# A change to a kernel

A Trainium2 kernel in raw Bass. Each change is traced through the code before it is run; then its result is given, and at the end why.

## The inputs

From the reference program:

~~~python
D_MODEL = 1024
BATCH = 1
SEQ = 1024
DEPTH = 1
GRID_W = 64
CTX_LEN = 256
EPS = 1e-6
NEG_INF = -1e30
ROPE_THETA = 10000.0
N_BRANCH = 3
BRANCH_WIDTH = 512
GDN_HEADS = 4
GDN_DK = 128
GDN_DV = 128
GDN_CHUNK = 64
GDN_CONV = 4
SWA_Q_HEADS = 8
SWA_KV_HEADS = 2
SWA_GROUP = SWA_Q_HEADS // SWA_KV_HEADS
SWA_HEAD_DIM = 64
SWA_WINDOW = 128
SWA_BLOCK = 128
LRU_WIDTH = 512
LRU_BLOCKS = 8
LRU_CONV = 4
LRU_C = 8.0
N_EXPERTS = 16
EXPERT_HIDDEN = 2048
EC_CAPACITY = 2
IN_SIZES = (GDN_HEADS * GDN_DK, GDN_HEADS * GDN_DK, GDN_HEADS * GDN_DV, GDN_HEADS * GDN_DV,
            2 * GDN_HEADS, 2 * GDN_HEADS,
            SWA_Q_HEADS * SWA_HEAD_DIM, SWA_KV_HEADS * SWA_HEAD_DIM, SWA_KV_HEADS * SWA_HEAD_DIM,
            LRU_WIDTH, LRU_WIDTH,
            N_BRANCH * D_MODEL)
IN_SPLITS = tuple(sum(IN_SIZES[:i + 1]) for i in range(len(IN_SIZES) - 1))
D_IN = sum(IN_SIZES)
kernel_name = 'hybrid_gdn_swa_rglru_ecmoe_prefix_dit'
F32 = jnp.float32
~~~

The reference program's inputs, by name, type and shape:

~~~text
x: float32 [1, 1024, 1024]
c: float32 [1, 1024]
ctx: float32 [1, 256, 1024]
c_ctx: float32 [1024]
w_ada: float32 [1, 1024, 6144]
b_ada: float32 [1, 6144]
norm1_g: float32 [1, 1024]
norm2_g: float32 [1, 1024]
w_in: float32 [1, 1024, 6928]
gdn_conv_w: float32 [1, 4, 1536]
gdn_a_log: float32 [1, 2, 4]
gdn_dt_bias: float32 [1, 2, 4]
gdn_onorm_g: float32 [1, 128]
swa_qnorm_g: float32 [1, 64]
swa_knorm_g: float32 [1, 64]
swa_sink: float32 [1, 8]
lru_conv_w: float32 [1, 4, 512]
lru_conv_b: float32 [1, 512]
lru_gate_w: float32 [1, 2, 2, 8, 64, 64]
lru_gate_b: float32 [1, 2, 2, 512]
lru_lambda: float32 [1, 2, 512]
w_branch: float32 [1, 3, 512, 1024]
w_out: float32 [1, 1024, 1024]
w_router: float32 [1, 1024, 16]
w_exp_gate: float32 [1, 16, 1024, 2048]
w_exp_up: float32 [1, 16, 1024, 2048]
w_exp_down: float32 [1, 16, 2048, 1024]
~~~

## The kernel

This version passes the check below. Parts that the changes do not touch are left out, as marked.

~~~python
from contextlib import ExitStack
import concourse.bass as bass
from concourse import mybir
from concourse.alu_op_type import AluOpType as ALU
ACT = mybir.ActivationFunctionType
F32 = mybir.dt.float32
U32 = mybir.dt.uint32
AX = mybir.AxisListType.X
P = 128
D = 1024
KD = D // P
SEQ, CTX = 1024, 256
CT, XT = CTX // P, SEQ // P
NT = CT + XT
TOK = CTX + SEQ
EPS = 1e-6
BIG = 1e30
GH, GC = 4, 64
W5 = 512
C5 = W5 // P
SH, SKV, HD = 8, 2, 64
NQK = SH + SKV
KEYS = 3 * P + CTX
NE, EH = 16, 2048
CAP = 2 * SEQ // NE
Q0, Z0, AB0, S0, XR0, Y0, G0 = 0, 1536, 2048, 2064, 2832, 3344, 3856
# ... lines 27 to 31 left out
    at, out = 0, {}
# ... lines 33 to 42 left out
        self.nc, self.io, self.ctx = nc, io, ctx
        self.ps = ctx.enter_context(nc.psum_tensor("ps", [P, 8, 512], F32))
# ... lines 45 to 49 left out
        self.hT = None
    def keep(self, name, shape, dt=F32):
        return self.ctx.enter_context(self.nc.sbuf_tensor(name, shape, dt))
    def sem(self, name):
        self.sems.append(self.nc.alloc_semaphore(name=name))
        return self.sems[-1]
# ... lines 56 to 72 left out
def adaln(core):
    nc, io, ps = core.nc, core.io, core.ps
    GW = 512
    NG = 6 * D // GW
    RING = 3
    s_par, s_ld, s_silu = core.sem("ada_params"), [core.sem(f"ada_w{i}") for i in range(RING)], core.sem("ada_silu")
    s_mm, s_ev, s_sc = core.sem("ada_mm"), core.sem("ada_evac"), core.sem("ada_scale")
# ... lines 80 to 85 left out
        block = ctx.enter_context(nc.Block())
        def load(sp, g, slot):
            sp.dma_start(w[:, slot], w_view[:, :, bass.ts(g, GW)]).then_inc(s_ld[slot], 16)
        @block.sync
        def _(sp):
            sp.dma_start(core.col[:], io["col"]).then_inc(s_par, 16)
            sp.dma_start(core.con[:], io["con"]).then_inc(s_par, 16)
            sp.dma_start(core.row[:], io["row"]).then_inc(s_par, 16)
            for slot in range(RING):
                load(sp, slot, slot)
            with sp.Fori(1, NG // RING) as i:
                for slot in range(RING):
                    sp.wait_ge(s_mm, RING * (i - 1) + slot + 1)
                    load(sp, RING * i + slot, slot)
        @block.scalar
        def _(act):
            act.wait_ge(s_par, 48)
            nc.scalar.activation(sc[:], cc, ACT.Silu).then_inc(s_silu, 1)
        @block.tensor
        def _(pe):
            pe.wait_ge(s_silu, 1)
            with pe.Fori(0, NG // RING) as i:
                for slot in range(RING):
                    pe.wait_ge(s_ld[slot], 16 * i + 16)
                    pe.wait_ge(s_ev, RING * i) if slot == 0 else None
                    for n in range(GW // P):
                        for k in range(KD):
                            mm = nc.tensor.matmul(ps[:, slot, 2 * n:2 * n + 2], w[:, slot, k, n * P:(n + 1) * P],
                                                  sc[:, k, :], start=(k == 0), stop=(k == KD - 1))
                    mm.then_inc(s_mm, 1)
# ... lines 116 to 132 left out
def norm1(core):
    nc, io, ps = core.nc, core.io, core.ps
    hT = core.hT
# ... lines 136 to 140 left out
    with ExitStack() as ctx:
# ... lines 142 to 146 left out
        block = ctx.enter_context(nc.Block())
# ... lines 148 to 153 left out
        def _(sp):
            def body(i, _, peeled):
                for j in range(2):
                    if not peeled:
                        sp.wait_ge(s_xn, 2 * (i - 1) + j + 1)
                    sp.dma_start(x[:, j, :], x_view[2 * i + j]).then_inc(s_ld[j], 16)
            rounds(sp, body)
        @block.scalar
        def _(act):
            def body(i, x_tiles, peeled):
# ... lines 164 to 182 left out
        def _(dve):
            def body(i, x_tiles, peeled):
# ... lines 185 to 205 left out
        def _(pe):
            def body(i, _, peeled):
                for j in range(2):
                    t = 2 * i + j
                    pe.wait_ge(s_xn, t + 1)
                    if not peeled:
                        pe.wait_ge(s_ea, 2 * (i - 1) + j + 1)
                        pe.wait_ge(s_ed, 2 * (i - 1) + j + 1)
                    for k in range(KD):
                        tr = nc.tensor.transpose(ps[:, 2 * j + k // H, (k % H) * P:(k % H + 1) * P],
                                                 xn[:, j, k * P:(k + 1) * P], ident)
                    tr.then_inc(s_tr, 1)
            rounds(pe, body)
class Serial:
    def __init__(self, eng, sem, base=0):
        self.eng, self.sem, self.base, self.n = eng, sem, base, 0
# ... lines 222 to 238 left out
    sp.dma_start(dst, core.io["w_in"].rearrange("(k p) n -> p k n", p=P)[:, :, col:col + width]).then_inc(sem, 16)
# ... lines 240 to 243 left out
def lru(core):
    nc, io, ps, hT = core.nc, core.io, core.ps, core.hT
    gy = core.branch[2]
    s_w = [core.sem(f"lru_w{i}") for i in range(2)]
    s_lgw, s_pad = core.sem("lru_gate_weights"), core.sem("lru_padding")
    s_mm, s_xr, s_gy = core.sem("lru_projected"), core.sem("lru_xr_kept"), core.sem("lru_gelu_kept")
# ... lines 250 to 254 left out
    with ExitStack() as ctx:
        def sb(name, shape):
            return ctx.enter_context(nc.sbuf_tensor(name, shape, F32))
# ... lines 258 to 262 left out
        R, I, T, S = (sb("lru_" + n, [P, 2, TOK]) for n in "RITS")
        iu = sb("lru_iu", [P, TOK])
        block = ctx.enter_context(nc.Block())
# ... lines 266 to 272 left out
        def _(sp):
            load_w_in(core, sp, w[:, 0], XR0, W5, s_w[0])
            load_w_in(core, sp, w[:, 1], Y0, W5, s_w[1])
            sp.dma_start(lgw[:].rearrange("p d g c n -> p (d g c n)"), io["lgw"]).then_inc(s_lgw, 16)
        @block.gpsimd
        def _(pool):
            nc.gpsimd.memset(xr[:, :, 0:2], 0.0)
            nc.gpsimd.memset(xr[:, :, 2 + CTX:5 + CTX], 0.0)
            nc.gpsimd.memset(xr[:, :, PADDED - 1:PADDED], 0.0).then_inc(s_pad, 1)
            for n, (c, d) in enumerate(UNITS):
                pool.wait_ge(s_ri, n + 1)
                pool.wait_ge(s_u, c + 1)
                if n:
                    pool.wait_ge(s_unit, n)
                for a, (at, num, _) in zip(u_of(c), ((0, CTX, 0), (CTX, SEQ, 0))):
                    op = nc.gpsimd.tensor_tensor(iu[:, at:at + num], I[:, d, at:at + num], a, ALU.mult)
                op.then_inc(s_iu, 1)
# ... lines 290 to 399 left out
PADK = P + SEQ + P
KEYCOLS = PADK + CTX
def swa_project(core, qT, kT, V):
    nc, io, ps, hT = core.nc, core.io, core.ps, core.hT
    flat = ps[:].rearrange("p b n -> p (b n)")
    s_w, s_zero, s_con = core.sem("swa_w"), core.sem("swa_zeroed"), core.sem("swa_tables")
    s_mm, s_v, s_sq, s_ss, s_rt, s_dve, s_rd = (core.sem("swap_" + n) for n in
                                          ("projected", "v_kept", "squares", "means", "roots", "dve_steps", "banks_read"))
    s_g, s_pp, s_rope, s_tr, s_ev = (core.sem("swap_" + n) for n in ("gained", "pool_products", "rotated", "transposed", "evacuated"))
    with ExitStack() as ctx:
        def sb(name, shape):
            return ctx.enter_context(nc.sbuf_tensor(name, shape, F32))
# ... lines 412 to 417 left out
        block = ctx.enter_context(nc.Block())
# ... lines 419 to 422 left out
        def heads(tile):
            return slice(NQ, NQK) if tile < CT else slice(0, NQK)
        def bank(tile):
            o = 1024 * (tile % 2)
            return flat[:, o:o + 768]
        @block.sync
        def _(sp):
            sp.dma_start(core.swa_con[:], io["swa_con"]).then_inc(s_con, 16)
            load_w_in(core, sp, w[:], S0, 768, s_w)
            sp.wait_ge(s_con, 16)
# ... lines 433 to 480 left out
        def _(act):
            def keep(n):
                act.wait_ge(s_tr, n + 1)
                o = 2048 + 1024 * (n % 2)
                if n >= CT:
                    nc.scalar.copy(qT[:, :, (n - CT) * P:(n - CT + 1) * P],
                                   flat[:, o:o + 512].rearrange("p (g q) -> p g q", g=4))
                at = PADK + n * P if n < CT else P + (n - CT) * P
                nc.scalar.copy(kT[:, at:at + P], flat[:, o + 512:o + 640]).then_inc(s_ev, 1)
# ... lines 490 to 540 left out
def swa_attend(core, qT, kT, V):
    nc, io, ps = core.nc, core.io, core.ps
# ... lines 543 to 547 left out
    with ExitStack() as ctx:
        def sb(name, shape):
            return ctx.enter_context(nc.sbuf_tensor(name, shape, F32))
        S = sb("swa_S", [P, 2, KEYS])
        pr = sb("swa_P", [P, 2, KEYS])
        PT = sb("swa_PT", [P, 2, 5, 4, P])
        sc = sb("swa_cols", [P, 2, 8])
        block = ctx.enter_context(nc.Block())
        mask = core.a("smask").rearrange("p (m s) -> p m s", m=3)
        sink = core.r("sink")
        JOBS = [(n, kv, g) for n in range(XT) for kv in range(SKV) for g in range(4)]
# ... lines 559 to 599 left out
        def _(dve):
# ... lines 601 to 611 left out
            for m, (n, kv, g) in enumerate(JOBS):
                b, o = m % 2, 1024 * (m % 2)
                kind = 0 if n == 0 else 2 if n == XT - 1 else 1
                slot = 2 * g + kv
# ... lines 616 to 627 left out
        def _(act):
# ... lines 629 to 636 left out
            for m, (n, kv, g) in enumerate(JOBS):
                b, slot = m % 2, 2 * g + kv
# ... lines 639 to 646 left out
def swa(core):
    core.branch[1] = core.keep("branch_swa", [P, C5, SEQ])
    with ExitStack() as ctx:
        def sb(name, shape):
            return ctx.enter_context(core.nc.sbuf_tensor(name, shape, F32))
        core.swa_con = sb("swa_tables_sb", [P, PSWA_N])
# ... lines 653 to 655 left out
class Gdn:
    def __init__(self, core, ctx):
        def sb(name, shape):
            return ctx.enter_context(core.nc.sbuf_tensor(name, shape, F32))
# ... lines 660 to 662 left out
def gdn_project(core, G):
    nc, io, ps, hT = core.nc, core.io, core.ps, core.hT
    flat = ps[:].rearrange("p b n -> p (b n)")
    GW = 256
    CH = 3 * C5
    s_w = [core.sem(f"gdn_w{i}") for i in range(2)]
    names = ("padded", "projected", "raw_kept", "conv", "silu", "by_tokens", "squares", "means", "roots", "dve_steps",
             "tok_kept", "turned_back", "turned_kept")
    s_pad, s_mm, s_raw, s_cv, s_si, s_tt, s_sq, s_ss, s_rt, s_dve, s_tk, s_tb, s_tbk = (core.sem("gdnp_" + n) for n in names)
    with ExitStack() as ctx:
        def sb(name, shape):
            return ctx.enter_context(nc.sbuf_tensor(name, shape, F32))
# ... lines 675 to 681 left out
        block = ctx.enter_context(nc.Block())
# ... lines 683 to 692 left out
        def _(sp):
            for n in range(CH * P // GW):
                if n >= 2:
                    sp.wait_ge(s_mm, 2 * (n - 1))
                load_w_in(core, sp, w[:, n % 2], Q0 + n * GW, GW, s_w[n % 2])
        @block.gpsimd
        def _(pool):
            for b in range(2):
                nc.gpsimd.memset(raw[:, b, 0:2], 0.0)
                nc.gpsimd.memset(raw[:, b, 2 + CTX:5 + CTX], 0.0)
                nc.gpsimd.memset(raw[:, b, PADDED - 1:PADDED], 0.0).then_inc(s_pad, 1)
# ... lines 704 to 803 left out
def gdn_gates(core, G):
    nc, io, ps, hT = core.nc, core.io, core.ps, core.hT
    s_w, s_ab, s_dve, s_x, s_z, s_be, s_g, s_sum, s_gb, s_e = (core.sem("gdng_" + n) for n in (
        "w", "projected", "dve_steps", "shifted", "exp", "beta", "decay", "summed", "sums_kept", "exps"))
    with ExitStack() as ctx:
        def sb(name, shape):
            return ctx.enter_context(nc.sbuf_tensor(name, shape, F32))
        w = sb("gdn_w_ab", [P, KD, 16])
        x, z, t1, t2, acc, ea = (sb("gdn_sp_" + n, [P, NT, 8]) for n in ("x", "z", "s", "q", "acc", "ea"))
        block = ctx.enter_context(nc.Block())
# ... lines 814 to 817 left out
        def _(sp):
            load_w_in(core, sp, w[:], AB0, 16, s_w)
        @block.tensor
        def _(pe):
            pe.wait_ge(s_w, 16)
            for t in range(NT):
                for k in range(KD):
                    mm = nc.tensor.matmul(ab[:, t, :], hT[:, k, t * P:(t + 1) * P], w[:, k, :],
                                          start=(k == 0), stop=(k == KD - 1))
            mm.then_inc(s_ab, 1)
            pe.wait_ge(s_g, 1)
            for d in range(2):
                nc.tensor.matmul(sums[:, :, 4 * d:4 * d + 4], core.k("tri128")[:, d * P:(d + 1) * P],
                                 G.g[:, :, 4 * d:4 * d + 4], start=True, stop=True)
            nc.tensor.matmul(total, core.k("blk"), G.g[:], start=True, stop=True).then_inc(s_sum, 1)
        @block.scalar
        def _(act):
            act.wait_ge(s_ab, 1)
            nc.scalar.activation(G.beta[:], ab[:, :, 8:16], ACT.Sigmoid).then_inc(s_be, 1)
            act.wait_ge(s_x, 1)
            nc.scalar.activation(z[:], x[:], ACT.Abs).then_inc(s_z, 1)
            act.wait_ge(s_z, 1)
            nc.scalar.activation(z[:], z[:], ACT.Exp, scale=-1.0).then_inc(s_z, 1)
            nc.scalar.activation(ea[:, 0, :], core.r("alog"), ACT.Exp).then_inc(s_z, 1)
            act.wait_ge(s_gb, 2)
            nc.scalar.activation(t1[:], G.gb[:], ACT.Exp).then_inc(s_e, 1)
            nc.scalar.activation(G.el[:], t2[:], ACT.Exp).then_inc(s_e, 1)
        @block.vector
        def _(dve):
# ... lines 847 to 855 left out
            dve.wait_ge(s_sum, 1)
            v.tensor_copy(G.gb[:], sums).then_inc(s_gb, 1)
            dve.wait_ge(s_gb, 1)
            v.tensor_tensor(t2[:], total, G.gb[:], ALU.subtract).then_inc(s_gb, 1)
            dve.wait_ge(s_e, 2)
# ... lines 861 to 867 stand in the diff
                 PT=LEVELS - 1, Pk=LEVELS - 1, X=LEVELS, powers=LEVELS, scaled=1, qe="latent", uw=1, w_kept=1, u_kept=1,
# ... lines 869 to 882 stand in the diff
        ident, ones = core.k("ident"), core.k("ones")
        tri, md, mdt, strict = (core.k(n).rearrange("p (d j) -> p d j", d=2) for n in ("tri", "md", "mdt", "strict"))
        HALF = [slice(0, GC), slice(GC, P)]
        def tile_of(s, d):
            return s if d == 0 else (CT - 1 - s if s < CT else NT + CT - 1 - s)
        def chunk(d, i):
            return i if d == 0 else 1 - i
        def wide(a):
            return a.unsqueeze(1).broadcast_to([P, GH, GC])
        def cols(a, t, d, n):
            return a[:, t, 4 * d:4 * d + 4].unsqueeze(2).broadcast_to([P, GH, n])
        def bank(d, b):
            return ps[:, 4 * d + b, :]
        def heads(a):
# ... lines 897 to 906 stand in the diff
                if s:
# ... lines 908 to 913 stand in the diff
                for c in BOTH:
                    t0 = t * P + GC * c
                    for hd in range(GH):
                        k = G.kT[:, hd, t0:t0 + GC]
                        mm = mmul(bank(d, 0)[HALF[c], 256 + GC * hd:256 + GC * hd + GC], k, k, start=True, stop=True)
                        if s >= CT:
                            mm = mmul(bank(d, 2)[HALF[c], GC * hd:GC * hd + GC], k, G.qT[:, hd, t0 - CTX:t0 - CTX + GC],
                                      start=True, stop=True)
                mm.then_inc(q["grams"], 1)
            def turn_A(s, d):
# ... lines 924 to 927 left out
                for c in BOTH:
                    for hd in range(GH):
                        mm = mmul(bank(d, 2)[HALF[c], GC * hd:GC * hd + GC], Pw[d][HALF[c], hd, :],
                                  ident[HALF[c], HALF[c]], start=True, stop=True)
                mm.then_inc(q["A_turned"], 1)
            def power(s, d, lev):
                q = S[d]
                if lev:
                    pe.wait_ge(q["Pk"], (LEVELS - 1) * s + lev)
                if lev < LEVELS - 1:
# ... lines 938 to 945 stand in the diff
                        if lev < LEVELS - 1:
                            mm = mmul(bank(d, 0)[HALF[c], at], XP[d][HALF[c], hd, 1, :], Pm, start=True, stop=True)
# ... lines 948 to 954 stand in the diff
                pe.wait_ge(q["X"], LEVELS * (s + 1))
                pe.wait_ge(q["scaled"], s + 1)
                pe.wait_ge(q["exp_rows"], s + 1)
                for c in BOTH:
# ... lines 959 to 965 stand in the diff
                if i == 0:
                    pe.wait_ge(q["w_kept"], s + 1)
                pe.wait_ge(q["state_kept"], 1 + 2 * s + i)
                for hd in range(GH):
                    mm = mmul(bank(d, 0)[HALF[c], P * hd:P * hd + P], wT[d][:, hd, HALF[c]], St[d][:, hd, :],
                              start=True, stop=True)
                mm.then_inc(q["ws"], 1)
            def scan_out(s, d, i):
                q, c = S[d], chunk(d, i)
# ... lines 975 to 977 left out
                for hd in range(GH):
                    mm = mmul(bank(d, 1)[:, P * hd:P * hd + P], ke[d][HALF[c], hd, :], vn[d][HALF[c], hd, :],
                              start=True, stop=True)
                mm.then_inc(q["state"], 1)
                if s >= CT:
                    if i == 0:
                        pe.wait_ge(q["qe"], s - CT + 1)
# ... lines 985 to 1009 stand in the diff
            step = Serial(dve, s_dve)
            def make_rows(s, d):
                if s:
                    dve.wait_ge(S[d]["grams"], s)
                v.tensor_tensor(rows[d][:], wide(tri[:, d, :]), cols(G.g, tile_of(s, d), d, GC), ALU.mult)                    .then_inc(S[d]["rows"], 1)
            def make_diffs(s, d):
                q, t = S[d], tile_of(s, d)
# ... lines 1017 to 1022 left out
            def make_A(s, d):
                q = S[d]
                dve.wait_ge(q["beta_mask"], s + 1)
                if s:
                    dve.wait_ge(q["powers"], LEVELS * s)
                v.tensor_tensor(Pw[d][:], heads(bank(d, 0)[:, 256:512]), bm[d][:], ALU.mult).then_inc(q["A"], 1)
                if s >= CT:
                    dve.wait_ge(q["exp_DT"], s - CT + 1)
                    v.tensor_tensor(QKD[d][:], heads(bank(d, 2)[:, 0:256]), DT[d][:], ALU.mult).then_inc(q["qkd"], 1)
            def first_X(s, d):
                q = S[d]
                dve.wait_ge(q["PT"], (LEVELS - 1) * s + 1)
                if s:
                    dve.wait_ge(q["uw"], s)
                v.scalar_tensor_tensor(XP[d][:, :, 0, :], XP[d][:, :, 1, :], -1.0, wide(core.k("ident64")),
                                       ALU.mult, ALU.add).then_inc(q["X"], 1)
            def next_X(s, d, lev):
# ... lines 1040 to 1047 stand in the diff
            def new_v(s, d, i):
                q, h = S[d], HALF[chunk(d, i)]
                dve.wait_ge(q["ws"], 2 * s + i + 1)
                dve.wait_ge(q["u_kept"], s + 1)
                v.tensor_tensor(flat(vn[d][h]), flat(u[d][h]), bank(d, 0)[h, :], ALU.subtract).then_inc(q["v_new"], 1)
            def new_state(s, d, i):
                q, c, t = S[d], chunk(d, i), tile_of(s, d)
                last = GC - 1 if d == 0 else 0
# ... lines 1056 to 1059 left out
                for hd in range(GH):
                    op = v.scalar_tensor_tensor(St[d][:, hd, :], St[d][:, hd, :], E[d][:, c, hd, last:last + 1],
                                                bank(d, 1)[:, P * hd:P * hd + P], ALU.mult, ALU.add)
                op.then_inc(q["state_kept"], 1)
                if s >= CT:
                    other = NT + CT - 1 - s
# ... lines 1066 to 1072 stand in the diff
                v.memset(St[d][:], 0.0).then_inc(S[d]["state_kept"], 1)
            for s in range(NT):
                for d in BOTH:
                    make_rows(s, d)
                for d in BOTH:
                    make_diffs(s, d)
                for d in BOTH:
# ... lines 1080 to 1093 left out
        def _(act):
            def exps(s, d):
                q = S[d]
                act.wait_ge(q["diffs"], s + 1)
                nc.scalar.activation(D[d][:], D[d][:], ACT.Exp, scale=-1.0).then_inc(q["exp_D"], 1)
# ... lines 1099 to 1102 left out
                if s > CT:
                    act.wait_ge(q["qe"], s - CT)
                nc.scalar.activation(E[d][:].rearrange("p c h j -> p (c h j)"), bank(d, 1), ACT.Exp).then_inc(q["exp_rows"], 1)
            def keep_PT(s, d, lev):
# ... lines 1107 to 1109 left out
                else:
                    act.wait_ge(q["powers"], LEVELS * s + lev)
                    if lev == 1:
                        act.wait_ge(q["X"], LEVELS * s + 1)
                nc.scalar.copy(XP[d][:, :, 1, :], heads(bank(d, 2)[:, 0:256])).then_inc(q["PT"], 1)
            def keep_P(s, d, lev):
                q = S[d]
                act.wait_ge(q["powers"], LEVELS * s + lev)
                nc.scalar.copy(Pw[d][:], heads(bank(d, 0)[:, 0:256])).then_inc(q["Pk"], 1)
# ... lines 1119 to 1137 stand in the diff
            tri_full = core.k("tri128").rearrange("p (d c j) -> p d c j", d=2, c=2)
            for s in range(NT):
                for d in BOTH:
                    q, t = S[d], tile_of(s, d)
                    if s:
                        pool.wait_ge(q["grams"], s)
                    for c in BOTH:
                        op = g.tensor_tensor(rows_full[d][:, c], wide(tri_full[:, d, c]), cols(G.g, t, d, GC), ALU.mult)
# ... lines 1146 to 1148 left out
                    g.tensor_tensor(bm[d][:], wide(strict[:, d, :]), cols(G.beta, t, d, GC), ALU.mult)                        .then_inc(q["strict_beta"], 1)
                for d in BOTH:
# ... lines 1151 to 1153 left out
                    g.tensor_tensor(bm[d][:], bm[d][:], D[d][:], ALU.mult).then_inc(q["beta_mask"], 1)
                for d in BOTH:
# ... lines 1156 to 1161 left out
                    g.tensor_tensor(ke[d][:], G.ktok[:, t], cols(G.el, t, d, P), ALU.mult).then_inc(q["scaled"], 1)
                if s < CT:
                    continue
                for d in BOTH:
# ... lines 1166 to 1170 left out
                    g.tensor_tensor(qe[d][:].rearrange("p h (c j) -> p h c j", c=2),
                                    G.qT[:, :, x:x + P].rearrange("p h (c j) -> p h c j", c=2),
                                    E[d][:].rearrange("p c h j -> p h c j"), ALU.mult).then_inc(q["qe"], 1)
def gdn_finish(core):
    nc, io, ps, hT = core.nc, core.io, core.ps, core.hT
    oT = core.branch[0]
    flat = ps[:].rearrange("p b n -> p (b n)")
    s_w, s_sq, s_ss, s_mean, s_rt, s_dve, s_dg, s_rows, s_mm, s_z, s_n, s_y = (core.sem("gdnf_" + n) for n in (
        "w", "squares", "sums", "means", "roots", "dve_steps", "diagonals", "rows", "projected", "silu", "normed", "done"))
    with ExitStack() as ctx:
        def sb(name, shape):
            return ctx.enter_context(nc.sbuf_tensor(name, shape, F32))
# ... lines 1183 to 1187 left out
        block = ctx.enter_context(nc.Block())
        sums = ps[:, 7, 0:XT * GH].rearrange("p (t h) -> p t h", h=GH)
        @block.sync
        def _(sp):
            load_w_in(core, sp, w[:], Z0, W5, s_w)
        @block.tensor
        def _(pe):
# ... lines 1195 to 1200 left out
            pe.wait_ge(s_w, 16)
            for n in range(2 * C5):
                c, half = divmod(n, 2)
# ... lines 1204 to 1208 left out
                mm.then_inc(s_mm, 1)
# ... lines 1210 to 1215 left out
        def _(act):
            nc.scalar.activation(sq[:], oT[:], ACT.Square).then_inc(s_sq, 1)
            act.wait_ge(s_mean, 1)
            nc.scalar.activation(st[:, 1], st[:, 0], ACT.Sqrt).then_inc(s_rt, 1)
            for n in range(2 * C5):
                c, half = divmod(n, 2)
                act.wait_ge(s_mm, n + 1)
                nc.scalar.activation(zs[:, c, 512 * half:512 * half + 512], ps[:, n % 3, :], ACT.Silu).then_inc(s_z, 1)
        @block.vector
        def _(dve):
# ... lines 1226 to 1231 left out
            for t in range(XT):
                if t >= 2:
                    dve.wait_ge(s_rows, t - 1)
                v.tensor_tensor(diag[:, t % 2], core.k("ident").unsqueeze(1).broadcast_to([P, GH, P]),
                                st[:, 2, t, :].unsqueeze(2).broadcast_to([P, GH, P]), ALU.mult).then_inc(s_dg, 1)
# ... lines 1237 to 1242 left out
            v.tensor_tensor(oT[:], oT[:], zs[:], ALU.mult).then_inc(s_y, 1)
            dve.wait_ge(s_y, 1)
def gdn(core, dump=None):
# ... lines 1246 to 1255 left out
def dump_many(core, parts):
    nc = core.nc
    s = nc.alloc_semaphore(name="dumped")
    with nc.Block() as block:
        @block.sync
        def _(sp):
            for at, ap in parts:
                n = 1
                for m in ap.shape[1:]:
                    n *= m
                names = "abcd"[:len(ap.shape) - 1]
                src = ap.rearrange(f"p {' '.join(names)} -> p ({' '.join(names)})") if len(names) > 1 else ap
# ... lines 1268 to 1309 stand in the diff
            with pe.Fori(1, KD // 2) as i:
# ... lines 1311 to 1327 stand in the diff
            with dve.Fori(0, KD // 2) as i:
                step = Serial(dve, s_dve, 4 * i)
# ... lines 1330 to 1342 stand in the diff
    s_dve, s_dg, s_mm, s_cp = (core.sem("rows_" + n) for n in ("dve_steps", "diagonals", "spread", "kept"))
    with ExitStack() as ctx:
        diag = ctx.enter_context(nc.sbuf_tensor("rows_diag", [P, 2, 4, P], F32))
        sc2 = ctx.enter_context(nc.sbuf_tensor("rows_scale2", [P, KD], F32))
        block = ctx.enter_context(nc.Block())
        mods = core.mods
        cols = (mods[:, 2 * KD:3 * KD, 0], sc2[:], mods[:, 3 * KD:4 * KD, 0], mods[:, 5 * KD:6 * KD, 0])
        JOBS = [(r, q) for r in range(4) for q in range(2)]
        @block.vector
        def _(dve):
            v = nc.vector
            step = Serial(dve, s_dve)
            step(v.scalar_tensor_tensor(sc2[:], mods[:, 4 * KD:5 * KD, 0], 1.0, core.c("n2"), ALU.add, ALU.mult))
            for n, (r, q) in enumerate(JOBS):
                if n >= 2:
                    dve.wait_ge(s_mm, n - 1)
                v.tensor_tensor(diag[:, n % 2], core.k("ident").unsqueeze(1).broadcast_to([P, 4, P]),
                                cols[r][:, 4 * q:4 * q + 4].unsqueeze(2).broadcast_to([P, 4, P]), ALU.mult).then_inc(s_dg, 1)
        @block.tensor
        def _(pe):
            for n, (r, q) in enumerate(JOBS):
                pe.wait_ge(s_dg, n + 1)
                nc.tensor.matmul(ps[:, n, :], core.k("ones"), diag[:, n % 2].rearrange("p a b -> p (a b)"),
                                 start=True, stop=True).then_inc(s_mm, 1)
        @block.scalar
        def _(act):
            for n, (r, q) in enumerate(JOBS):
                act.wait_ge(s_mm, n + 1)
                row = rows[:, r, :] if r < 3 else core.moe_gain[:]
                nc.scalar.copy(row[:, 512 * q:512 * q + 512], ps[:, n, :]).then_inc(s_cp, 1)
            act.wait_ge(s_cp, len(JOBS))
def project_out(core, mixT, rows, affT, h2_dram):
    nc, io, ps = core.nc, core.io, core.ps
    s_w, s_x, s_o, s_h = core.sem("out_w"), [core.sem(f"out_x_in{i}") for i in range(2)], \
        [core.sem(f"out_stored{i}") for i in range(2)], [core.sem(f"h2_stored{i}") for i in range(2)]
    names = ("projected", "x1", "squares", "means", "roots", "dve_steps", "h2", "turned", "turned_kept", "logits", "max",
             "exps", "probs", "probs_turned", "aff_kept", "bank_read")
    s_mm, s_x1, s_sq, s_ss, s_rt, s_dve, s_h2, s_tr, s_tk, s_lg, s_mx, s_ex, s_pr, s_pt, s_ak, s_br = (core.sem("out_" + n) for n in names)
    with ExitStack() as ctx:
        def sb(name, shape):
            return ctx.enter_context(nc.sbuf_tensor(name, shape, F32))
# ... lines 1384 to 1389 left out
        block = ctx.enter_context(nc.Block())
# ... lines 1391 to 1394 left out
        def _(sp):
            sp.dma_start(w[:], io["w_out"].rearrange("(k p) n -> p k n", p=P)).then_inc(s_w, 16)
            sp.dma_start(wr[:], io["w_router"].rearrange("(k p) n -> p k n", p=P)).then_inc(s_w, 16)
# ... lines 1398 to 1502 left out
def choose(core, affT, idx, gate):
    nc, ps = core.nc, core.ps
    ROUNDS = CAP // 8
    s_dve, s_sel, s_tr, s_end = (core.sem("topk_" + n) for n in ("steps", "chosen", "turned", "kept"))
    with ExitStack() as ctx:
        best = ctx.enter_context(nc.sbuf_tensor("topk_best", [NE, CAP], F32))
        at = ctx.enter_context(nc.sbuf_tensor("topk_at", [NE, CAP], U32))
        at_f = ctx.enter_context(nc.sbuf_tensor("topk_at_f", [NE, CAP], F32))
        block = ctx.enter_context(nc.Block())
# ... lines 1512 to 1526 left out
        def _(pe):
            pe.wait_ge(s_sel, 1)
            nc.tensor.transpose(ps[:, 0, 0:NE], at_f[:], core.k("ident")[0:NE, 0:NE])
            nc.tensor.transpose(ps[:, 0, 64:64 + NE], best[:], core.k("ident")[0:NE, 0:NE]).then_inc(s_tr, 1)
def experts(core, idx, gate, h2_dram):
    nc, io, ps = core.nc, core.io, core.ps
    PIECES_E, RING, FN = 12, 6, EH // 512
    s_w = [core.sem(f"moe_w{i}") for i in range(RING)]
# ... lines 1535 to 1538 left out
    with ExitStack() as ctx:
        def sb(name, shape, dt=F32):
            return ctx.enter_context(nc.sbuf_tensor(name, shape, dt))
# ... lines 1542 to 1544 left out
        si, hid, hT = sb("moe_silu_sb", [P, 2, 512]), sb("moe_hidden_sb", [P, 2, 512]), sb("moe_hiddenT", [P, FN, 4, P])
        y = sb("moe_y_sb", [P, 2, D])
        block = ctx.enter_context(nc.Block())
# ... lines 1548 to 1551 left out
        def _(sp):
            def load(e, j):
                sp.dma_start(w[:, j % RING, :], pieces[e, j]).then_inc(s_w[j % RING], 16)
# ... lines 1555 to 1584 left out
        def _(pe):
# ... lines 1586 to 1589 left out
            def body(i, peeled):
                for b in range(2):
# ... lines 1592 to 1608 left out
                    for n in range(FN):
                        if not (peeled and b == 0 and n < 2):
                            pe.wait_ge(s_hid, FN * e + n - 1)
                        for u in range(2):
                            j = 2 * n + u
                            pe.wait_ge(s_w[j % RING], 16 * (2 * e + j // RING + 1))
# ... lines 1615 to 1620 left out
                    for n in range(FN):
                        j = 2 * FN + n
                        pe.wait_ge(s_w[j % RING], 16 * (2 * e + j // RING + 1))
# ... lines 1624 to 1637 left out
        def _(act):
            def body(i, peeled):
                for b in range(2):
                    e = 2 * i + b
                    act.wait_ge(s_xt, e + 1)
                    nc.scalar.copy(xT[:, b].rearrange("p k t -> p (k t)"), ps[:, 4:6, :].rearrange("p b n -> p (b n)")).then_inc(s_xk, 1)
                    for n in range(FN + 1):
# ... lines 1645 to 1649 left out
                        if n:
# ... lines 1651 to 1653 left out
                            nc.scalar.copy(hT[:, n - 1].rearrange("p f t -> p (f t)"), ps[:, 4 + (n - 1) % 2, :]).then_inc(s_hk, 1)
# ... lines 1655 to 1658 left out
        def _(dve):
            v = nc.vector
            def body(i, peeled):
                for b in range(2):
# ... lines 1663 to 1673 left out
                    v.scalar_tensor_tensor(y[:, b, :], ps[:, 6:8, :].rearrange("p b n -> p (b n)"), gcur[:, b:b + 1],
                                           core.moe_gain[:], ALU.mult, ALU.mult).then_inc(s_y, 1)
# ... lines 1676 to 1678 left out
def tail(core, dump):
    nc = core.nc
    h2_dram = nc.dram_tensor("h2_rows", [SEQ, D], F32, kind="Internal").ap()
    with ExitStack() as ctx:
        def sb(name, shape, dt=F32):
            return ctx.enter_context(nc.sbuf_tensor(name, shape, dt))
        mixT = sb("mixT", [P, KD, SEQ])
        core.phase(merge, mixT)
        rows = sb("mod_rows_sb", [P, 3, D])
        core.phase(mod_rows, rows)
        if dump == "mixT":
            return dump_sbuf(core, mixT[:].rearrange("p a b -> p (a b)"))
        core.phase(project_out, mixT, rows, core.affT, h2_dram)
    if dump == "x1":
        return
    return h2_dram
# ... lines 1695 to 1702 stand in the diff
        with ExitStack() as mixers:
            core.ctx = mixers
            core.hT = core.keep("hT", [P, KD, TOK])
            core.phase(norm1)
            core.branch = [core.keep("branch_gdn", [P, C5, SEQ]), None, None]
            if dump in (None, "gdn", "gdnp", "x1"):
# ... lines 1709 to 1726 left out
def dump_sbuf(core, ap):
    nc = core.nc
    s = nc.alloc_semaphore(name="dumped")
    with nc.Block() as block:
        @block.sync
        def _(sp):
            sp.dma_start(core.io["out"], ap).then_inc(s, 16)
            sp.wait_ge(s, 16)
def host_arrays(i):
# ... lines 1736 to 1767 left out
    for kind in range(3):
# ... lines 1769 to 1773 left out
    by_tile = lambda v: v.reshape(XT, P, 32).transpose(1, 0, 2).reshape(P, -1)
    con = dict(ident=np.eye(P), ones=np.ones((P, P)), ident64=lo == j, blk=same, tri128=tri128, tri=tri, md=md, mdt=mdt,
               strict=strict, smask=np.concatenate(sm, 1), cos=by_tile(np.cos(ang)), sin=by_tile(np.sin(ang)))
    swa_con = np.concatenate([np.asarray(con[n], f) for n in PSWA], axis=1)
    con = np.concatenate([np.asarray(con[n], f) for n in PCON], axis=1)
    gw = g["lru_gate_w"][0]
    lgw = np.zeros((P, 2, 2, C5, P), f)
    for b in range(8):
# ... lines 1782 to 1788 stand in the diff
    wg, wu, wd = g["w_exp_gate"][0], g["w_exp_up"][0], g["w_exp_down"][0]
    pieces = np.empty((NE, 12, P, 4096), f)
    for q in range(4):
        for u, a in enumerate((wg, wu)):
            pieces[:, 2 * q + u] = a[:, :, 512 * q:512 * q + 512].reshape(NE, KD, P, 512).transpose(0, 2, 1, 3).reshape(NE, P, -1)
        pieces[:, 8 + q] = wd[:, 512 * q:512 * q + 512].reshape(NE, 4, P, D).transpose(0, 2, 1, 3).reshape(NE, P, -1)
# ... lines 1795 to 1799 left out
def kernel(**inputs):
# ... lines 1801 to 1805 left out
    io = {n: nc.dram_tensor(n, a.shape, F32, kind="ExternalInput").ap() for n, a in arrays.items()}
    io["out"] = nc.dram_tensor("out", [SEQ, D], F32, kind="ExternalOutput").ap()
# ... lines 1808 to 1810 left out
~~~

## The check

Each version is built for the chip and then run in the instruction-level simulator with its race detector on. The run must end, and the outputs must be finite and agree with the reference within bounds. A version can fail by a data race, a semaphore race, a deadlock, NaN or inf, wrong values, a read of memory that it has not written, or a refusal by the build. The simulator fills memory that was never written with NaN and refuses most reads of bytes that still belong to an earlier tile.

## Change 1, to the kernel above

~~~diff
--- before.py
+++ after.py
@@ -861,7 +861,7 @@
             dve.wait_ge(s_be, 1)
             step(v.tensor_tensor(G.bg[:], G.beta[:], t1[:], ALU.mult))
 def gdn_scan(core, G):
-    nc, ps = core.nc, core.ps
+    nc, io, ps, hT = core.nc, core.io, core.ps, core.hT
     oT = core.branch[0]
     LEVELS = 6
     names = dict(rows=1, rows_full=1, grams=1, diffs=1, exp_D=1, exp_DT="latent", exp_rows=1, beta_mask=1, A=1, qkd="latent", A_turned=1,
@@ -869,14 +869,22 @@
                  ws=2, v_new=2, o="2 latent", state=2, state_kept="1 + 2", o_kept="2 latent", strict_beta=1)
     S = [{n: core.sem(f"gdns_{n}{d}") for n in names} for d in range(2)]
     s_dve = core.sem("gdns_dve_steps")
+    GROUPS, FILL, STAGES = 3 * KD, 3, 13
+    JOBS = 2 * GROUPS
+    s_gw, s_gst = [core.sem(f"gate_w{i}") for i in range(2)], [core.sem(f"gate_stored{i}") for i in range(2)]
+    s_gmm, s_gcp = core.sem("gate_multiplied"), core.sem("gate_copied")
     with ExitStack() as ctx:
+        gw0 = ctx.enter_context(nc.sbuf_tensor("gate_w_sb", [P, KD, P], F32))
+        gw = (gw0[:], core.late[:, 1, :].rearrange("p (k n) -> p k n", k=KD))
+        gl = core.late[:, 0, :].rearrange("p (b t) -> p b t", b=2)
         def sb(name, shape):
             return [ctx.enter_context(nc.sbuf_tensor(f"gdns_{name}{d}", shape, F32)) for d in range(2)]
         rows, D, DT, bm = (sb(n, [P, GH, GC]) for n in ("rows", "D", "DT", "bm"))
         diff = rows
         QKD, Pw = sb("QKDT", [P, GH, GC]), sb("P", [P, GH, GC])
         XP = sb("XP", [P, GH, 2, GC])
-        kbg, ke, vb, u, vn, St, wT, qe = (sb(n, [P, GH, P]) for n in ("kbg", "ke", "vb", "u", "vn", "S", "wT", "qe"))
+        kbg, ke, vb, u, St, wT, qe = (sb(n, [P, GH, P]) for n in ("kbg", "ke", "vb", "u", "S", "wT", "qe"))
+        vn = u
         rows_full = sb("rows_full", [P, 2, GH, GC])
         E = sb("E", [P, 2, GH, GC])
         block = ctx.enter_context(nc.Block())
@@ -897,10 +905,46 @@
             return a.rearrange("p (h j) -> p h j", h=GH)
         def flat(a):
             return a.rearrange("p h e -> p (h e)")
+        def right(hd):
+            return slice(4 * GC + GC * hd, 5 * GC + GC * hd)
         BOTH = range(2)
+        def last_place(job):
+            return (KD * job + KD - 1) // FILL
+        def jobs_between(a, b):
+            return [j for j in range(JOBS) if a <= last_place(j) < b]
+        @block.sync
+        def _(sp):
+            def load(g, slot):
+                sp.dma_start(gw[slot], io["w_gates"][g].rearrange("p (k n) -> p k n", k=KD)).then_inc(s_gw[slot], 16)
+            def store(i, j):
+                sp.wait_ge(s_gcp, 12 * i + j + 1)
+                sp.dma_start(core.gate_dram[2 * i + j // 6, j % 2, :, (j // 2) % 3, :], gl[:, j % 2, :])\
+                    .then_inc(s_gst[j % 2], 16)
+            load(0, 0)
+            load(1, 1)
+            for i in range(GROUPS // 6):
+                for j in range(12):
+                    store(i, j)
+                    if j % 2 and 6 * i + j // 2 + 2 < GROUPS:
+                        load(6 * i + j // 2 + 2, (j // 2) % 2)
+            for b in BOTH:
+                sp.wait_ge(s_gst[b], 16 * GROUPS)
         @block.tensor
         def _(pe):
             mmul = nc.tensor.matmul
+            def fill(s, stage):
+                place = STAGES * s + stage
+                for n in range(FILL * place, min(FILL * place + FILL, JOBS * KD)):
+                    job, k = divmod(n, KD)
+                    g, half = divmod(job, 2)
+                    if k == 0 and half == 0:
+                        pe.wait_ge(s_gw[g % 2], 16 * (g // 2 + 1))
+                    if k == 0 and job >= 2:
+                        pe.wait_ge(s_gcp, job - 1)
+                    mm = mmul(ps[:, 3 + 4 * half, :], gw[g % 2][:, k, :], hT[:, k, CTX + 512 * half:CTX + 512 * half + 512],
+                              start=(k == 0), stop=(k == KD - 1))
+                    if k == KD - 1:
+                        mm.then_inc(s_gmm, 1)
             def grams(s, d):
                 q, t = S[d], tile_of(s, d)
                 pe.wait_ge(q["rows"], s + 1)
@@ -908,6 +952,8 @@
                     pe.wait_ge(q["v_new"], 2 * s)
                     pe.wait_ge(q["state_kept"], 1 + 2 * s)
                     pe.wait_ge(q["w_kept"], s)
+                if s > CT:
+                    pe.wait_ge(q["o_kept"], 2 * (s - CT))
                 mmul(bank(d, 0)[:, 0:256], core.k("blk"), flat(rows[d][:]), start=True, stop=True)
                 pe.wait_ge(q["rows_full"], s + 1)
                 mmul(bank(d, 1), ones, rows_full[d][:].rearrange("p c h j -> p (c h j)"), start=True, stop=True)
@@ -938,8 +984,6 @@
                     pe.wait_ge(q["PT"], (LEVELS - 1) * s + lev + 1)
                 if lev:
                     pe.wait_ge(q["X"], LEVELS * s + lev)
-                if lev == 1 and s > CT:
-                    pe.wait_ge(q["o_kept"], 2 * (s - CT))
                 for c in BOTH:
                     for hd in range(GH):
                         at, Pm = slice(GC * hd, GC * hd + GC), Pw[d][HALF[c], hd, :]
@@ -948,7 +992,7 @@
                         if lev < LEVELS - 2:
                             mm = mmul(bank(d, 2)[HALF[c], at], Pm, XP[d][HALF[c], hd, 1, :], start=True, stop=True)
                         if lev:
-                            mm = mmul(bank(d, 3)[HALF[c], at], Pm, XP[d][HALF[c], hd, 0, :], start=True, stop=True)
+                            mm = mmul(bank(d, 2)[HALF[c], right(hd)], Pm, XP[d][HALF[c], hd, 0, :], start=True, stop=True)
                 mm.then_inc(q["powers"], 1)
             def uw(s, d):
                 q = S[d]
@@ -959,7 +1003,7 @@
                     for hd in range(GH):
                         X = XP[d][HALF[c], hd, 0, :]
                         mmul(bank(d, 1)[HALF[c], P * hd:P * hd + P], X, vb[d][HALF[c], hd, :], start=True, stop=True)
-                        mm = mmul(bank(d, 2 + c)[:, GC * hd:GC * hd + GC], kbg[d][HALF[c], hd, :], X, start=True, stop=True)
+                        mm = mmul(bank(d, 2 - 2 * c)[:, GC * hd:GC * hd + GC], kbg[d][HALF[c], hd, :], X, start=True, stop=True)
                 mm.then_inc(q["uw"], 1)
             def scan_ws(s, d, i):
                 q, c = S[d], chunk(d, i)
@@ -985,25 +1029,31 @@
                     else:
                         pe.wait_ge(q["o_kept"], 2 * (s - CT) + 1)
                     for hd in range(GH):
-                        o = bank(d, 3)[:, GC * hd:GC * hd + GC]
+                        o = bank(d, 2)[:, right(hd)]
                         mmul(o, St[d][:, hd, :], qe[d][:, hd, HALF[c]], start=True, stop=False)
                         mm = mmul(o, vn[d][HALF[c], hd, :], QKD[d][HALF[c], hd, :], start=False, stop=True)
                     mm.then_inc(q["o"], 1)
             for s in range(NT):
                 for d in BOTH:
                     grams(s, d)
+                fill(s, 0)
                 for d in BOTH:
                     turn_A(s, d)
+                fill(s, 1)
                 for lev in range(LEVELS):
                     for d in BOTH:
                         power(s, d, lev)
+                    fill(s, 2 + lev)
                 for d in BOTH:
                     uw(s, d)
+                fill(s, 8)
                 for i in BOTH:
                     for d in BOTH:
                         scan_ws(s, d, i)
+                    fill(s, 9 + 2 * i)
                     for d in BOTH:
                         scan_out(s, d, i)
+                    fill(s, 10 + 2 * i)
         @block.vector
         def _(dve):
             v = nc.vector
@@ -1040,8 +1090,10 @@
                 q = S[d]
                 dve.wait_ge(q["powers"], LEVELS * s + lev + 1)
                 dve.wait_ge(q["X"], LEVELS * s + lev)
+                if lev < LEVELS - 2:
+                    dve.wait_ge(q["PT"], (LEVELS - 1) * s + lev + 2)
                 v.tensor_tensor(XP[d][:, :, 0, :], XP[d][:, :, 0, :],
-                                heads(bank(d, 3)[:, 0:256]), ALU.add).then_inc(q["X"], 1)
+                                heads(bank(d, 2)[:, 256:512]), ALU.add).then_inc(q["X"], 1)
             def keep_u(s, d):
                 dve.wait_ge(S[d]["uw"], s + 1)
                 v.tensor_copy(flat(u[d][:]), bank(d, 1)).then_inc(S[d]["u_kept"], 1)
@@ -1066,7 +1118,7 @@
                     if other < s:
                         dve.wait_ge(S[1 - d]["o_kept"], 2 * (other - CT) + 2)
                     x = (t - CT) * P + GC * c
-                    v.tensor_tensor(oT[:, :, x:x + GC], oT[:, :, x:x + GC], heads(bank(d, 3)[:, 0:256]),
+                    v.tensor_tensor(oT[:, :, x:x + GC], oT[:, :, x:x + GC], heads(bank(d, 2)[:, 256:512]),
                                     ALU.add).then_inc(q["o_kept"], 1)
             step(v.memset(oT[:], 0.0))
             for d in BOTH:
@@ -1119,19 +1171,28 @@
             def keep_w(s, d):
                 act.wait_ge(S[d]["uw"], s + 1)
                 nc.scalar.copy(wT[d][:, :, 0:GC], heads(bank(d, 2)[:, 0:256]))
-                nc.scalar.copy(wT[d][:, :, GC:P], heads(bank(d, 3)[:, 0:256])).then_inc(S[d]["w_kept"], 1)
+                nc.scalar.copy(wT[d][:, :, GC:P], heads(bank(d, 0)[:, 0:256])).then_inc(S[d]["w_kept"], 1)
+            def copy_gates(s, a, b):
+                for j in jobs_between(STAGES * s + a, STAGES * s + b):
+                    act.wait_ge(s_gmm, j + 1)
+                    if j >= 2:
+                        act.wait_ge(s_gst[j % 2], 16 * (j // 2))
+                    nc.scalar.copy(gl[:, j % 2, :], ps[:, 3 + 4 * (j % 2), :]).then_inc(s_gcp, 1)
             for s in range(NT):
                 for d in BOTH:
                     exps(s, d)
                 for d in BOTH:
                     keep_PT(s, d, 0)
+                copy_gates(s, 0, 1)
                 for lev in range(1, LEVELS):
                     for d in BOTH:
                         keep_P(s, d, lev)
                         if lev < LEVELS - 1:
                             keep_PT(s, d, lev)
+                    copy_gates(s, lev, lev + 1)
                 for d in BOTH:
                     keep_w(s, d)
+                copy_gates(s, LEVELS, STAGES)
         @block.gpsimd
         def _(pool):
             g = nc.gpsimd
@@ -1268,42 +1329,42 @@
                 sp.dma_start(core.io["out"][:, at:at + n], src).then_inc(s, 16)
             sp.wait_ge(s, 16 * len(parts))
 def merge(core, mixT):
-    nc, io, ps, hT = core.nc, core.io, core.ps, core.hT
-    s_w = [core.sem(f"mix_w{i}") for i in range(2)]
+    nc, io, ps = core.nc, core.io, core.ps
+    s_w, s_gl = [core.sem(f"mix_w{i}") for i in range(2)], [core.sem(f"mix_logits{i}") for i in range(2)]
     s_mm, s_sg, s_dve, s_m, s_sum = (core.sem("mix_" + n) for n in ("multiplied", "sigmoids", "dve_steps", "banks_read", "summed"))
     with ExitStack() as ctx:
         def sb(name, shape):
             return ctx.enter_context(nc.sbuf_tensor(name, shape, F32))
-        wg = sb("mix_w_gates", [P, 2, KD, 3, P])
         wb = sb("mix_w_branch", [P, 2, 3, C5, P])
-        sg = sb("mix_sigmoids", [P, 3, 512])
+        sg = sb("mix_sigmoids", [P, 2, 3, 512])
         block = ctx.enter_context(nc.Block())
         @block.sync
         def _(sp):
-            def load(c, b):
-                sp.dma_start(wg[:, b].rearrange("p k i n -> p (k i n)"), io["w_gates"][c]).then_inc(s_w[b], 16)
-                sp.dma_start(wb[:, b].rearrange("p i k n -> p (i k n)"), io["w_mix"][c]).then_inc(s_w[b], 16)
-            for b in range(2):
-                load(b, b)
+            def body(i, first):
+                for b in range(2):
+                    if not first:
+                        sp.wait_ge(s_mm, 4 * (i - 1) + 2 * b + 2)
+                    sp.dma_start(wb[:, b].rearrange("p i k n -> p (i k n)"), io["w_mix"][2 * i + b]).then_inc(s_w[b], 16)
+                    for half in range(2):
+                        if not (first and b == 0):
+                            sp.wait_ge(s_sum, 4 * i + 2 * b + half - 1)
+                        sp.dma_start(sg[:, half].rearrange("p g t -> p (g t)"),
+                                     core.gate_dram[2 * i + b, half].rearrange("p g t -> p (g t)")).then_inc(s_gl[half], 16)
+            body(0, True)
             with sp.Fori(1, KD // 2) as i:
-                for b in range(2):
-                    sp.wait_ge(s_mm, 4 * (i - 1) + 2 * b + 2)
-                    load(2 * i + b, b)
+                body(i, False)
         @block.tensor
         def _(pe):
             def body(i, first):
                 for b in range(2):
-                    pe.wait_ge(s_w[b], 32 * i + 32)
+                    pe.wait_ge(s_w[b], 16 * i + 16)
                     for half in range(2):
-                        t0 = 512 * half
-                        if not (first and b == 0 and half == 0):
-                            pe.wait_ge(s_m, 4 * i + 2 * b + half)
+                        if not (first and b == 0):
+                            pe.wait_ge(s_m, 4 * i + 2 * b + half - 1)
                         for g in range(3):
-                            for k in range(KD):
-                                nc.tensor.matmul(ps[:, g, :], wg[:, b, k, g, :], hT[:, k, CTX + t0:CTX + t0 + 512],
-                                                 start=(k == 0), stop=(k == KD - 1))
                             for k in range(C5):
-                                mm = nc.tensor.matmul(ps[:, 3 + g, :], wb[:, b, g, k, :], core.branch[g][:, k, t0:t0 + 512],
+                                mm = nc.tensor.matmul(ps[:, 3 * half + g, :], wb[:, b, g, k, :],
+                                                      core.branch[g][:, k, 512 * half:512 * half + 512],
                                                       start=(k == 0), stop=(k == C5 - 1))
                         mm.then_inc(s_mm, 1)
             body(0, True)
@@ -1311,17 +1372,10 @@
                 body(i, False)
         @block.scalar
         def _(act):
-            def body(i, first):
+            with act.Fori(0, KD // 2) as i:
                 for j in range(4):
-                    act.wait_ge(s_mm, 4 * i + j + 1)
-                    if not (first and j == 0):
-                        act.wait_ge(s_sum, 4 * i + j)
-                    for g in range(3):
-                        a = nc.scalar.activation(sg[:, g, :], ps[:, g, :], ACT.Sigmoid)
-                    a.then_inc(s_sg, 1)
-            body(0, True)
-            with act.Fori(1, KD // 2) as i:
-                body(i, False)
+                    act.wait_ge(s_gl[j % 2], 32 * i + 16 * (j // 2) + 16)
+                    nc.scalar.activation(sg[:, j % 2], sg[:, j % 2], ACT.Sigmoid).then_inc(s_sg, 1)
         @block.vector
         def _(dve):
             v = nc.vector
@@ -1330,13 +1384,12 @@
                 for b in range(2):
                     for half in range(2):
                         dve.wait_ge(s_sg, 4 * i + 2 * b + half + 1)
-                        for g in range(2):
-                            v.tensor_tensor(sg[:, g, :], sg[:, g, :], ps[:, 3 + g, :], ALU.mult)
-                        v.tensor_tensor(sg[:, 2, :], sg[:, 2, :], ps[:, 5, :], ALU.mult).then_inc(s_m, 1)
+                        dve.wait_ge(s_mm, 4 * i + 2 * b + half + 1)
+                        v.tensor_tensor(sg[:, half], sg[:, half], ps[:, 3 * half:3 * half + 3, :], ALU.mult).then_inc(s_m, 1)
                         dve.wait_ge(s_m, 4 * i + 2 * b + half + 1)
-                        step(v.tensor_tensor(sg[:, 0, :], sg[:, 0, :], sg[:, 1, :], ALU.add))
+                        step(v.tensor_tensor(sg[:, half, 0, :], sg[:, half, 0, :], sg[:, half, 1, :], ALU.add))
                         v.tensor_tensor(mixT[:, bass.ds(2 * i + b, 1), 512 * half:512 * half + 512].rearrange("p a t -> p (a t)"),
-                                        sg[:, 0, :], sg[:, 2, :], ALU.add).then_inc(s_sum, 1)
+                                        sg[:, half, 0, :], sg[:, half, 2, :], ALU.add).then_inc(s_sum, 1)
 ROWS = ("mix_gain", "scale2", "shift2", "moe_gain")
 def mod_rows(core, rows):
     nc, ps = core.nc, core.ps
@@ -1695,8 +1748,9 @@
 def program(nc, io, upto=99, dump=None):
     with ExitStack() as whole:
         core = Core(nc, io, whole)
-        core.moe_gain = core.keep("moe_gain_row", [P, D])
-        core.affT = core.keep("affT", [NE, SEQ])
+        core.late = core.keep("gain_and_affinities", [P, 2, D])
+        core.moe_gain, core.affT = core.late[:, 0, :], core.late[0:NE, 1, :]
+        core.gate_dram = nc.dram_tensor("gate_logits", [KD, 2, P, 3, 512], F32, kind="Internal").ap()
         idx, gate = core.keep("expert_tokens", [P, NE], U32), core.keep("expert_gates", [P, NE])
         if dump != "moe_only":
             core.phase(adaln)
@@ -1782,7 +1836,7 @@
         o = 64 * (b % 2)
         lgw[o:o + 64, :, :, b // 2, o:o + 64] = gw[:, :, b].transpose(2, 0, 1, 3)
     w_in = g["w_in"][0]
-    w_gates = w_in[:, G0:].reshape(KD, P, 3, KD, P).transpose(3, 1, 0, 2, 4).reshape(KD, P, -1)
+    w_gates = w_in[:, G0:].reshape(KD, P, 3, KD, P).transpose(3, 2, 1, 0, 4).reshape(3 * KD, P, -1)
     wb = g["w_branch"][0].copy()
     wb[1] = wb[1].reshape(2, 4, HD, D).transpose(1, 0, 2, 3).reshape(W5, D)
     w_mix = wb.reshape(3, C5, P, KD, P).transpose(3, 2, 0, 1, 4).reshape(KD, P, -1)
~~~

### Trace

1. The hunks, in order.
 - `gdn_scan` header: binds `io` and `hT`; adds `s_gw[2]`, `s_gst[2]`, `s_gmm`, `s_gcp`; adds `gw0` and the views `gw[1]`, `gl` of `core.late`; drops `vn` and aliases it to `u`.
 - New sync stream: loads gate weights, stores logits to `core.gate_dram`.
 - New `fill` on the tensor engine, into banks 3 and 7.
 - `grams`: gains the `o_kept` wait that `power` loses.
 - `power`: X product moves from bank 3 left to bank 2 columns 256:512.
 - `uw`: second half of w moves from bank 3 to bank 0.
 - `scan_out`: o moves to bank 2 right. `fill` calls are inserted.
 - `next_X`: gains a `PT` wait and reads bank 2 right. `new_state` reads o there.
 - ACT: `keep_w` reads bank 0; `copy_gates` is added.
 - `merge`: sigmoid inputs come from DRAM; `sg` is doubled; PSUM sets are 0..2 and 3..5.
 - `program`: `late` holds `moe_gain` and `affT`; `gate_dram` is made. Host: `w_gates` is permuted.

2. Space and aliasing of `late`. `gw0` is 8·128·4 = 4096 bytes per partition. The removed `vn` pair was 2·4·128·4 = 4096. `late` is 8192, against 4096 + 4096 for the old row and `affT`, since fewer partitions still reserve the bytes. Growth is zero. `merge` shrinks by the two `wg` slots. `moe_gain` is written in `mod_rows` and `affT` belongs to `project_out`, both after the scan; the last stores are covered by `sp.wait_ge(s_gst[b], 16 * GROUPS)`, 24 stores each. No overlap of lifetimes appears.

3. Does `vn = u` destroy something needed? `new_v` computes `u[h] - bank0[h]` in place, one half per chunk, after `u_kept`. Nothing else printed reads `u`; the state and o matmuls read only `vn[HALF[c]]`, after this write. `keep_u` of the next step waits `uw` at s+1, and the Trainium skill's tensor-engine page says matmuls complete in program order, so the state and o matmuls of step s have finished. Closed.

4. Gate indices. Job = 2g+half, 48 jobs of 8 matmuls = 384; places 0..129 offer 390; `last_place(47)` = 383//3 = 127. Every job is issued and copied. Host order is (c, branch, p, k, n), so g = 3c+branch. Job 12i+j is stored at `[2i + j//6, j%2, :, (j//2)%3]`; for job 19 (i=1, j=7), g=9, c=3, branch 0, half 1: index [3,1,:,0]. It agrees. `hT` columns CTX+512·half match the removed `merge` code.

5. Gate slots. Load g+2 follows store of job 2g+1, which waited `s_gcp` ≥ 2g+2, so both halves of g were multiplied. For g=4 the tensor engine waits `s_gw[0]` ≥ 48, the third load of slot 0. Copy j waits `s_gst[j%2]` ≥ 16·(j//2): job 2 waits 16 and job 47 waits 368, the store of job 45. Only one DMA per semaphore is in flight, so partial increments cannot satisfy a wait early. Bank 3 or 7 is rewritten by job j only after `s_gcp` ≥ j-1, the copy of j-2. Each accumulation has its bank alone, so no other `start=True` clears its bits.

6. Can ACT and the tensor engine block each other? Job j starts at place 8j//3; job j-2 ends exactly three places earlier. Start stage 8 needs a copy from stage 5, done by ACT after `keep_P` at level 5, which needs `power(4)`, already issued. Start stage 9 needs stage 6, copied after `keep_w`, which needs `uw`, issued before `fill(s, 8)`. Start stage 4 needs stage 1, behind `keep_PT` level 1, which needs `power(0)`. Start stage 0 of s+1 needs stage 10 of s, copied after `keep_w(s)`. ACT in `copy_gates(s, 6, 13)` needs fills through stage 12, and scans of s need from ACT only work issued before it. No cycle.

7. Bank 2 during the powers. `power(lev)` writes left for lev<4 and right for lev≥1. ACT's `keep_PT(lev+1)` reads left while DVE's `next_X(lev)` reads right: do two readers collide in the bank? For lev 1..3, DVE waits PT ≥ 5s+lev+2, the count after `keep_PT(lev+1)`. At lev 3 that is 5s+5. At lev 4 no left product is made, and `power(4)` had itself waited PT ≥ 5s+5. The next `power` waits `X` ≥ 6s+lev, so DVE's read is over. The new DVE wait needs `keep_PT(lev+1)`, which needs only `powers` at the level DVE already waits for, plus fills of earlier stages. Closed in both respects.

8. `uw` with bank 0. Its last readers were `keep_P` at levels up to 5; `power(5)` waited Pk 5s+5. Bank 2 right is done by `X` ≥ 6(s+1). The two row halves write all 128 partitions, but to bank 2 and bank 0, so row tiles do not share a bank. `keep_w` reads both, and `scan_ws` waits `w_kept` before overwriting bank 0. Consequently the w move holds.

9. o in bank 2 right. At i=0 the `w_kept` wait and the X wait already cover bank 2; at i=1 `o_kept` ≥ 2(s-CT)+1. `grams(s)` for s>CT waits 2(s-CT), both reads of the previous step, before it or `turn_A` writes bank 2. At s = CT there is no earlier o. The removed wait in `power` is subsumed. Each o group is a start then an accumulate with no intervening write of the bank.

10. `merge`, with m = 4i+2b+half. The sg load waits `s_sum` ≥ m-1, job m-2's completion. ACT waits 32i+16b+16: for m=2, 32 on `s_gl[0]`, its second load. The tensor engine waits `s_w[b]` ≥ 16i+16 and `s_m` ≥ m-1, freeing banks 3·half. For m=5, it waits 4, job 3's read. `wb` reload waits 4(i-1)+2b+2, both jobs of that slot. DVE now waits both `s_sg` and `s_mm`. Its three-bank read has one PSUM input, and the Trainium skill's advanced page allows several PSUM banks in one instruction. Serial adds stay four per trip, matching base 4i. Sync's first trip waits `s_sum` 1 then 2, both reachable from loads already issued.

11. Operands: DMAs touch SBUF and DRAM only; dynamic `gate_dram[2 * i + b, half]` has the form of `pieces[e, j]`. The DRAM logits are all written and awaited within the scan's block before `merge` loads them.

12. Nothing traced fails. The riskiest access is the pair of readers on bank 2 in `next_X`; it is closed by `dve.wait_ge(q["PT"], (LEVELS - 1) * s + lev + 2)`. Residual doubt lies in left-out waits of `turn_A` and the DVE order. The forecast is a pass.

Verdict before the run: it passes the check (chance of passing: 84 in 100).

### Result

The version passed the check.

## Why change 1 passed

A near version failed with a data race:

~~~text
PsumBankConflict: PSUM bank conflict (core 0): DVE READ(ps) and the earlier Activation READ(ps) both use PSUM bank 2, partitions 0-31, and nothing orders them: the earlier instruction is Activation instruction #155 and engine DVE is only synchronized with Activation instructions through #151.
Prior Instruction I-7877 : ACT TensorCopy wait:S[gdns_powers0]>=2 out=[dt.float32@gdns_XP0_set+64:[[512, 128], [128, 4], [1, 64]]] in=[dt.float32@ps_set+1024:[[4096, 128], [1, 256]]]  update:S[gdns_PT0]++1
[cut]
~~~

From that version to this one:

~~~diff
--- before.py
+++ after.py
@@ -1091,6 +1091,6 @@
                 dve.wait_ge(q["powers"], LEVELS * s + lev + 1)
                 dve.wait_ge(q["X"], LEVELS * s + lev)
-                if lev < LEVELS - 1:
-                    dve.wait_ge(q["PT"], (LEVELS - 1) * s + lev + 1)
+                if lev < LEVELS - 2:
+                    dve.wait_ge(q["PT"], (LEVELS - 1) * s + lev + 2)
                 v.tensor_tensor(XP[d][:, :, 0, :], XP[d][:, :, 0, :],
                                 heads(bank(d, 2)[:, 256:512]), ALU.add).then_inc(q["X"], 1)
~~~

The change moves the X product from `bank(d, 3)` to `bank(d, 2)[HALF[c], right(hd)]`, beside the transposed power in columns 0:256. After `power(lev)`, for lev 1 to 3, ACT's `keep_PT(lev + 1)` reads the left half and DVE's `next_X(lev)` the right half; both wait for the same `powers` count. The kernel before the change kept them apart by using two banks.

The deciding rule comes from the message and the Trainium skill's PSUM page: two engines must not use one bank and quadrant together, two reads in different columns included.

What holds it is `dve.wait_ge(q["PT"], (LEVELS - 1) * s + lev + 2)`. `keep_PT(0)` raises `PT` to 5s+1, so `keep_PT(lev + 1)` raises it to 5s+lev+2.

The near version waited for 5s+lev+1, which is `keep_PT(lev)`, one copy too early. Its message names the ACT copy that waits `gdns_powers0` >= 2 and reads from ps element 1024, which is bank 2 left: `keep_PT(0, 0, 2)`. The printed part does not identify the DVE instruction; it is likely `next_X(0, 0, 1)`, for which `PT` >= 2 was too low and 3 is right. At lev 4 and 5 no left product is written, so no wait is needed.

On a chip. No chip run of this version is shown, and a pass in the simulator leaves that open.

The trace in hindsight. The forecast was right, by the right cause. Step 7 decided it: it asked whether two readers collide in bank 2 and recounted `PT` to 5s+lev+2.

Step 7, false: "needs only `powers` at the level DVE already waits for, plus fills of earlier stages". ACT's earlier `copy_gates` also waits `s_gst`, and for d=1 direction 0's copies come first. Neither makes a cycle: store j-2 needs only copies up to j-2.

Step 2, false: "`merge` shrinks by the two `wg` slots". They free 24,576 bytes, but `sg` gains 6,144, so the net is 18,432.

Step 12 left the unprinted waits of `turn_A` and the DVE order open; the pass settles them for the simulator only.

To carry over. When a change moves a product into a PSUM bank that another engine still reads, check that a semaphore count covers that engine's last read of the bank for this step, even where both only read and their columns differ.
